# Two-layer modulated transformer with gated FFNs, convolution, pooling and local attention

A Trainium2 kernel in Tile, and a series of changes to it. Each change is traced through the code, then its result is given.

Each layer runs a gated FFN, a mixing block (convolution, pooling, windowed attention) and a second FFN over 512 tokens and 256 context tokens, kept as eight [128, 768] tiles; layer 1 uses the context in its first FFN and for keys and values, then drops it. Weights stream as 1024-column units: `nc.sync` loads a unit into a `stg` slot, ScalarE copies it to the high half of an `hl` tile, and VectorE's `w_rest` subtracts to form the low half, so each product with a unit's block is three F32R matmuls into PSUM. A Python event queue (`defer`, `adv`, `flush`), driven by modelled TensorE time in `self.t`, decides the order in which instructions are written. The block runs under `tc.manual_schedule()`, so each engine keeps its written order, while Tile adds the semaphores and holds back a tile's first write until a slot of its tag is released.

## The inputs

The reference program's inputs, by name, type and shape:

~~~text
x: float32 [1, 512, 1024]
c: float32 [1, 1024]
ctx: float32 [1, 256, 1024]
c_ctx: float32 [1024]
w_mod: float32 [2, 1024, 9216]
b_mod: float32 [2, 9216]
norm_g: float32 [2, 3, 1024]
ffn_w_in: float32 [2, 2, 1024, 5632]
ffn_w_out: float32 [2, 2, 2816, 1024]
w_in: float32 [2, 1024, 2560]
conv_w: float32 [2, 3, 256]
pool_w: float32 [2, 4, 64, 64]
pool_scale: float32 [2, 256]
rpb: float32 [2, 8, 15, 31]
w_out: float32 [2, 1024, 1024]
final_g: float32 [1024]
~~~

## The kernel

This version passes the check below.

~~~python
import heapq
import numpy as np
import concourse.bass as bass
from concourse import mybir
F32 = mybir.dt.float32
F32R = mybir.dt.float32r
AF = mybir.ActivationFunctionType
OP = mybir.AluOpType
AX = mybir.AxisListType
PSUM = bass.MemoryType.PSUM
DRAM = bass.MemoryType.DRAM
P = 128
D = 1024
KT = 8
NX = 512
NCTX = 256
T = NX + NCTX
NF = 22
DEPTH = 2
EPS = 1e-6
CHUNKS = [[0, 1]] + [list(range(2 + 4 * i, 6 + 4 * i)) for i in range(5)]
UNIT = 1024
FFN_UNITS = 66
MIX_UNITS = 20
LAYER_UNITS = 2 * FFN_UNITS + MIX_UNITS + 8
MIX_TILES = [None, 8, 12, 4, 0, 9, 13, 2, 6, None, 10, 14, 5, 1, 11, 15, 3, 7]
X, C = (0, 512, 0), (512, 256, 1)
XA, XB = (0, 256, 0), (256, 256, 0)
C_C, C_B, C_G, C_FG, C_CW, C_PS, C_PW = 0, 16, 160, 208, 216, 228, 232
NPAR = 232 + 512
K_ID, K_MASK, K_INV, K_EDGE = 0, 128, 224, 226
NCONST = 226 + 32
def flat(ap):
    return ap.rearrange("p a c -> p (a c)")
class Builder:
    NSTG, NHL, NG, NWM = 4, 6, 6, 3
    def __init__(self, tc, nc, ins, out):
        self.tc, self.nc, self.ins, self.out = tc, nc, ins, out
        self.cnt = 0
        self.t = self.base = 0.0
        self.events = []
        self.busy = False
        self.ready = set()
        self.sqs = {}
        self.sq_rest = None
        self.mod_done = set()
    def nm(self, s):
        self.cnt += 1
        return f"{s}_{self.cnt}"
    def bank(self):
        return self.psum.tile([P, 512], F32, tag="b", name=self.nm("b"))
    def tmp(self):
        return self.work.tile([P, 512], F32, tag="tmp", name=self.nm("tmp"))
    def small(self, n):
        return self.pers.tile([P, n], F32, tag="small", bufs=16, name=self.nm("sm"))
    def mixt(self, shape, tag, bufs, dt=F32):
        return self.mix.tile(shape, dt, tag=tag, bufs=bufs, name=self.nm(tag))
    def defer(self, us, fn, tag=None):
        self.cnt += 1
        heapq.heappush(self.events, (max(self.t, self.base) + us, self.cnt, tag, fn))
    def take(self, e):
        self.busy, busy = True, self.busy
        self.base, base = e[0], self.base
        e[3]()
        self.base, self.busy = base, busy
    def adv(self, cols):
        self.t += cols / 2400.0
        while not self.busy and self.events and self.events[0][0] <= self.t:
            self.take(heapq.heappop(self.events))
    def flush(self, until, *tags):
        while not until():
            e = min(x for x in self.events if x[2] in tags)
            self.events.remove(e)
            heapq.heapify(self.events)
            self.take(e)
    def flush_tag(self, tag, *more):
        self.flush(lambda: all(e[2] != tag for e in self.events), tag, *more)
    def flush_all(self):
        while self.events:
            self.take(heapq.heappop(self.events))
    def init_stream(self):
        order = []
        for l in range(DEPTH):
            b = l * LAYER_UNITS
            order += range(b, b + FFN_UNITS + MIX_UNITS)
            wo = list(range(b + FFN_UNITS + MIX_UNITS, b + FFN_UNITS + MIX_UNITS + 8))
            order += wo + wo
            order += range(b + FFN_UNITS + MIX_UNITS + 8, b + LAYER_UNITS)
        self.order = order
        self.w_dma = self.w_split = self.w_used = self.w_base = 0
        self.w_limit = 4
        self.stg, self.hl, self.w_low = {}, {}, {}
    def w_load(self, upto):
        while self.w_dma < min(upto, len(self.order)):
            t = self.pers.tile([P, UNIT], F32, tag="stg", bufs=self.NSTG, name=self.nm("stg"))
            self.nc.sync.dma_start(t, self.ins["w"][self.order[self.w_dma]])
            self.stg[self.w_dma] = t
            self.w_dma += 1
    def w_prep(self, upto):
        while self.w_split < min(upto, self.w_limit, len(self.order)):
            u = self.w_split
            self.w_load(u + 1)
            t = self.pers.tile([P, 2, 8, P], F32R, tag="hl", bufs=self.NHL, name=self.nm("hl"))
            self.nc.scalar.copy(flat(t[:, 0]), self.stg[u])
            self.hl[u] = self.w_low[u] = t
            self.w_split += 1
            self.defer(1.2, lambda u=u: self.w_rest(u), "low")
    def w_rest(self, u):
        if u in self.w_low:
            t = self.w_low.pop(u)
            self.nc.vector.tensor_tensor(flat(t[:, 1]), self.stg.pop(u), flat(t[:, 0]).bitcast(F32), OP.subtract)
            self.defer(1.0, lambda: self.w_load(u + 1 + self.NSTG), "load")
    def w_next(self, more=False):
        if not more:
            self.w_base = self.w_used
        u = self.w_used
        self.w_prep(max(self.w_base + self.NHL - 1, u + 1))
        for i in sorted(self.w_low):
            if i <= u:
                self.w_rest(i)
        self.w_used += 1
        return self.hl.pop(u)
    def w_free(self):
        self.w_base += 1
        self.w_prep(self.w_base + self.NHL - 1)
    def mm(self, w, b, xs, first, last):
        mm = self.nc.tensor.matmul
        whi, wlo = w[:, 0, b, :], w[:, 1, b, :]
        for o, hi, lo in xs:
            mm(o, whi, hi, start=first, stop=False)
            mm(o, whi, lo, start=False, stop=False)
        for o, hi, lo in xs:
            mm(o, wlo, hi, start=False, stop=last)
        self.adv(3 * sum(x[1].shape[-1] for x in xs))
    def mm3(self, o, a, b, first=True, last=True):
        mm = self.nc.tensor.matmul
        mm(o, a[0], b[0], start=first, stop=False)
        mm(o, a[0], b[1], start=False, stop=False)
        mm(o, a[1], b[0], start=False, stop=last)
        n = 1
        for d in b[0].shape[1:]:
            n *= d
        self.adv(3 * n)
    def transposes(self, ps, srcs):
        for i, a in enumerate(srcs):
            self.nc.tensor.transpose(ps[:, i * P:(i + 1) * P], a, self.ident)
        self.adv(260 * len(srcs))
    def split(self, hi, lo, src, wait=1.0, tag="split", after=None):
        self.nc.scalar.copy(hi, src)
        def low():
            self.nc.vector.tensor_tensor(lo, src, hi.bitcast(F32), OP.subtract)
            if after is not None:
                after()
        self.defer(wait, low, tag)
    def mod_put(self, l, c0, n, v, src):
        nc = self.nc
        dst = self.M[l][:, v, c0:c0 + n]
        b = C_B + l * 72 + c0
        slot = c0 // 8
        nc.vector.tensor_tensor(dst, src, self.par[:, b:b + n], OP.add)
        if slot % 3 == 1:
            g = C_G + (l * 3 + slot // 3) * 8 + c0 % 8
            nc.vector.scalar_tensor_tensor(out=dst, in0=dst, scalar=1.0, in1=self.par[:, g:g + n], op0=OP.add, op1=OP.mult)
        elif slot in (2, 8):
            nc.vector.tensor_scalar(dst, dst, 0.5, None, OP.mult)
        self.mod_done.add((l, c0))
    def mod_add(self, acc, k, src):
        for v in range(2):
            sc = self.sc[:, 2 * k + v: 2 * k + v + 1]
            if k == 0:
                self.nc.vector.tensor_scalar(acc[:, v], src, sc, None, OP.mult)
            else:
                self.nc.vector.scalar_tensor_tensor(out=acc[:, v], in0=src, scalar=sc, in1=acc[:, v], op0=OP.mult, op1=OP.add)
    def mod_fold(self, l, c0, n, acc):
        for v in range(2):
            ps = self.bank()
            self.transposes(ps, [acc[:, v, b * P:(b + 1) * P] for b in range(n)])
            r = self.small(4)[:, :n]
            self.nc.vector.tensor_reduce(r, ps[:, :n * P].rearrange("p (b c) -> p b c", b=n), axis=AX.X, op=OP.add)
            self.mod_put(l, c0, n, v, r)
    def mod_acc(self, n):
        return self.wm_pool.tile([P, 2, n * P], F32, tag="acc", bufs=1, name=self.nm("acc"))
    def mod_load(self, l, cb, kh):
        t = self.wm_pool.tile([P, 4, 512], F32, tag="wm", bufs=self.NWM, name=self.nm("wm"))
        self.nc.sync.dma_start(t, self.ins["wm"][l, cb, kh])
        return t
    def mod_chain(self, blocks, first=0, wait=8.0):
        if not blocks:
            return
        nxt = {}
        def block(i, w):
            l, cb = blocks[i]
            acc = self.mod_acc(4)
            more = i + 1 < len(blocks)
            step = 1.5 if i < first else 2.6
            def add(k):
                self.mod_add(acc, k, w[k // 4][:, k % 4, :])
                if k == 4 and more:
                    nxt[0] = self.mod_load(*blocks[i + 1], 0)
            def fold():
                self.mod_fold(l, cb * 4, 4, acc)
                if more:
                    nxt[1] = self.mod_load(*blocks[i + 1], 1)
                    w2 = dict(nxt)
                    self.defer(1.0, lambda: block(i + 1, w2), "mod")
            for k in range(KT):
                self.defer(k * step, lambda k=k: add(k), "mod")
            self.defer(KT * step + 3.0, fold, "mod")
        w = {kh: self.mod_load(*blocks[0], kh) for kh in range(2)}
        self.defer(wait, lambda: block(0, w), "mod")
    def mcol(self, l, v, slot, k):
        self.flush(lambda: any((l, slot * 8 + k - j) in self.mod_done for j in range(k % 4 + 1)), "mod")
        return self.M[l][:, v, slot * 8 + k: slot * 8 + k + 1]
    def sq_add(self, st, k):
        nc = self.nc
        c0, n, _ = st
        xs = self.x[k][:, c0:c0 + n]
        if k == 0:
            a = self.sqs[st] = self.work.tile([P, 512], F32, tag="sqs", bufs=2, name=self.nm("sqs"))
            nc.scalar.activation(a[:, :n], xs, AF.Square)
            return
        a = self.sqs[st]
        sq = self.tmp()
        nc.scalar.activation(sq[:, :n], xs, AF.Square)
        self.sq_flush()
        self.sq_rest = lambda: nc.vector.tensor_tensor(a[:, :n], a[:, :n], sq[:, :n], OP.add)
    def sq_flush(self):
        if self.sq_rest is not None:
            self.sq_rest()
            self.sq_rest = None
    def rstd(self, st):
        nc = self.nc
        nb = st[1] // P
        self.sq_flush()
        a = self.sqs.pop(st)
        ps = self.bank()
        self.transposes(ps, [a[:, b * P:(b + 1) * P] for b in range(nb)])
        ms, r, t = (self.small(4)[:, :nb] for _ in range(3))
        nc.vector.tensor_reduce(ms, ps[:, :nb * P].rearrange("p (b c) -> p b c", b=nb), axis=AX.X, op=OP.add)
        nc.vector.tensor_scalar(ms, ms, 1.0 / D, EPS, OP.mult, OP.add)
        nc.scalar.activation(t, ms, AF.Sqrt)
        nc.vector.reciprocal(r, t)
        nc.vector.tensor_tensor(t, r, r, OP.mult)
        nc.vector.tensor_tensor(t, t, ms, OP.mult)
        nc.vector.tensor_scalar(t, t, -0.5, 1.5, OP.mult, OP.add)
        nc.vector.tensor_tensor(r, r, t, OP.mult)
        return r
    def spread(self, st, r):
        bc = self.bank()
        self.transposes(bc, [r[:, b:b + 1].broadcast_to([P, P]) for b in range(st[1] // P)])
        return bc
    def norm_tile(self, l, i, st, bc, k):
        nc = self.nc
        c0, n, v = st
        a, sh = self.mcol(l, v, 3 * i + 1, k), self.mcol(l, v, 3 * i, k)
        t, hf = self.tmp()[:, :n], self.tmp()[:, :n]
        hi, lo = self.hhi[k][:, c0:c0 + n], self.hlo[k][:, c0:c0 + n]
        nc.vector.tensor_tensor(t, self.x[k][:, c0:c0 + n], bc[:, :n], OP.mult)
        nc.scalar.activation(hi, t, AF.Identity, bias=sh, scale=a)
        nc.gpsimd.tensor_scalar(hf, t, a, sh, OP.mult, OP.add)
        def rest():
            nc.vector.tensor_tensor(lo, hf, hi.bitcast(F32), OP.subtract)
            self.ready.add((st, k))
        return rest
    def with_rstd(self, st, then, wait):
        tag = ("norm", st)
        def first():
            r = self.rstd(st)
            self.defer(2.3, lambda: then(self.spread(st, r)), tag)
        self.defer(wait, first, tag)
    def norm(self, l, i, st, wait):
        self.ready -= {(st, k) for k in range(KT)}
        tag = ("norm", st)
        def tiles(bc, k, rest):
            more = self.norm_tile(l, i, st, bc, k) if k < KT else None
            if rest is not None:
                rest()
            if k < KT:
                self.defer(1.3 * st[1] / 512 if k else 0.0, lambda: tiles(bc, k + 1, more), tag)
        self.with_rstd(st, lambda bc: tiles(bc, 0, None), wait)
    def h(self, st, k):
        self.flush(lambda: (st, k) in self.ready, ("norm", st))
        c = slice(st[0], st[0] + st[1])
        return self.hhi[k][:, c], self.hlo[k][:, c]
    def gemm_group(self, st, tiles, ks, wof, src):
        ps = {t: self.bank()[:, :st[1]] for t in tiles}
        for ki, k in enumerate(ks):
            hi, lo = src(k)
            for t in tiles:
                w, b = wof(t, k)
                self.mm(w, b, [(ps[t], hi, lo)], ki == 0, ki == len(ks) - 1)
        return ps
    def gemm_last(self, l, slot, streams, ks, wget, src, then, skip=0, free=0):
        for si, st in enumerate(streams):
            for gr in ((0, 1, 2, 3), (4,), (5,), (6,), (7,)) if si == 0 else ((n,) for n in range(8)):
                if si == 0 and gr[0] < skip:
                    continue
                ps = self.gemm_group(st, gr, ks, wget(gr), lambda k: src(st, k))
                for n in gr:
                    self.x_update(l, slot, st, n, ps[n])
                    self.sq_add(st, n)
                if free and si == len(streams) - 1 and gr[-1] % free == free - 1:
                    self.w_free()
            then(st, self.W1 if si == 0 else self.W2)
    def x_update(self, l, slot, st, n, ps):
        c0, w, v = st
        xs = self.x[n][:, c0:c0 + w]
        self.nc.vector.scalar_tensor_tensor(out=xs, in0=ps, scalar=self.mcol(l, v, slot, n), in1=xs, op0=OP.mult, op1=OP.add)
    def gate(self, f, a_ps, b_ps, c0, n):
        nc = self.nc
        s = self.tmp()[:, :n]
        g = self.g[f]
        hi, lo = g[:, 0, c0:c0 + n], g[:, 1, c0:c0 + n]
        nc.scalar.activation(s, a_ps, AF.Silu)
        def prod():
            nc.vector.tensor_tensor(s, s, b_ps, OP.mult)
            self.defer(0.7, high, "gate")
        def high():
            nc.scalar.copy(hi, s)
            self.defer(0.7, low, "gate")
        def low():
            nc.vector.tensor_tensor(lo, s, hi.bitcast(F32), OP.subtract)
            self.g_cols[f] += n
        self.defer(0.6, prod, "gate")
    def joined(self, streams):
        return (X, C if C in streams else None)
    def ffn_in(self, f, streams):
        wa, wb = self.w_next(), self.w_next(True)
        _, part = self.joined(streams)
        bx = [self.bank() for _ in range(2)]
        bc = self.bank() if part else None
        for w, wt in enumerate((wa, wb)):
            for k in range(KT):
                xs = [(bx[w], self.hhi[k][:, :512], self.hlo[k][:, :512])]
                if part:
                    xs.append((bc[:, w * 256:(w + 1) * 256], self.hhi[k][:, 512:], self.hlo[k][:, 512:]))
                self.mm(wt, k, xs, k == 0, k == KT - 1)
        self.gate(f, bx[0], bx[1], 0, 512)
        if part:
            self.gate(f, bc[:, :256], bc[:, 256:], 512, 256)
    def ffn_in_first(self, fs, streams):
        ws = {}
        for f in fs:
            for w in (0, 1):
                ws[(f, w)] = self.w_next(len(ws) > 0)
        for st in streams:
            ps = self.gemm_group(st, list(ws), range(KT), lambda t, k: (ws[t], k), lambda k: self.h(st, k))
            for f in fs:
                self.gate(f, ps[(f, 0)], ps[(f, 1)], st[0], st[1])
    def ffn_out(self, l, slot, fs, streams, then=None):
        npu = 8 // len(fs)
        ws = []
        total = sum(s[1] for s in streams)
        def wof(n, f):
            if n // npu == len(ws):
                ws.append(self.w_next(then is not None and len(ws) > 0))
            return ws[n // npu], (n % npu) * len(fs) + fs.index(f)
        def src(st, f):
            self.flush(lambda: self.g_cols[f] == total, "gate")
            c = slice(st[0], st[0] + st[1])
            return self.g[f][:, 0, c], self.g[f][:, 1, c]
        if then is not None:
            self.gemm_last(l, slot, streams, fs, lambda gr: wof, src, then, free=npu)
            return
        full, part = self.joined(streams)
        for n in range(8):
            bx = self.bank()
            if part and n % 2 == 0:
                bc = self.bank()
            for fi, f in enumerate(fs):
                w, b = wof(n, f)
                xs = [(bx, *src(full, f))]
                if part:
                    xs.append((bc[:, n % 2 * 256:n % 2 * 256 + 256], *src(part, f)))
                self.mm(w, b, xs, fi == 0, fi == len(fs) - 1)
            self.x_update(l, slot, full, n, bx)
            if part and n % 2 == 1:
                for m in (n - 1, n):
                    self.x_update(l, slot, part, m, bc[:, m % 2 * 256:m % 2 * 256 + 256])
    def ffn(self, l, s, streams, mods, then, start=None):
        slot = 2 if s == 0 else 8
        self.g, self.g_cols = {}, dict.fromkeys(range(NF), 0)
        name = f"{l}{s}"
        with self.tc.tile_pool(name="wm" + name, bufs=1, reuse_waits="tile") as self.wm_pool, \
                self.tc.tile_pool(name="g" + name, bufs=1, reuse_waits="tile") as self.gpool:
            if start is not None:
                start()
            else:
                self.mod_chain(mods)
            pending = None
            for ci, fs in enumerate(CHUNKS):
                for f in fs:
                    self.g[f] = self.gpool.tile([P, 2, T], F32R, tag="g", bufs=self.NG, name=self.nm("g"))
                if ci == 0:
                    self.ffn_in_first(fs, streams)
                else:
                    for i, f in enumerate(fs):
                        self.ffn_in(f, streams)
                        if i == (1 if start is not None and ci == 1 else 0):
                            self.ffn_out(l, slot, pending, streams)
                pending = fs
            self.flush_tag("mod")
            self.ffn_out(l, slot, pending, streams, then)
    def project(self, w, streams, step=None):
        pieces = [(st, self.bank()[:, :st[1]]) for st in streams]
        for k in range(KT):
            self.mm(w, k, [(ps, *self.h(st, k)) for st, ps in pieces], k == 0, k == KT - 1)
            if step is not None:
                step(k)
        return pieces
    def values(self, half, w, tiles):
        nc = self.nc
        st = X if tiles[0] < 4 else C
        bs = [self.bank()[:, :256] for _ in tiles]
        for k in range(KT):
            self.h(st, k)
            wt = w[k // 4]
            ws = [flat(wt[:, i])[:, k % 4 * 256:k % 4 * 256 + 256] for i in range(2)]
            for t, o in zip(tiles, bs):
                c = slice(t * P, t * P + P)
                self.mm3(o, (self.hhi[k][:, c], self.hlo[k][:, c]), ws, k == 0, k == KT - 1)
        for b in range(0, len(tiles), 2):
            sb = self.tmp()
            for i in range(2):
                nc.scalar.copy(sb[:, i * 256:(i + 1) * 256], bs[b + i])
            rows = self.vd[tiles[b] * P:(tiles[b] + 2) * P, half * 256:(half + 1) * 256]
            nc.scalar.dma_start(rows.rearrange("(t p) n -> p t n", p=P), sb.rearrange("p (t n) -> p t n", t=2))
    def values_load(self, g):
        nc = self.nc
        vf = self.mixt([P, 10, P], "vf", 1)
        cols = slice(g * P, (g + 1) * P)
        rc = self.vd[0:512, cols].rearrange("(r c) n -> r c n", c=64)
        def load():
            for j in range(4):
                c = (0, 8, 24, 32)[j]
                for rg in range(2):
                    nc.scalar.dma_start(vf[:, 2 * j + rg, :], rc[4 * rg:4 * rg + 4, c:c + 32, :])
            nc.scalar.dma_start(vf[:, 8:10, :], self.vd[512:768, cols].rearrange("(t p) n -> p t n", p=P))
        self.defer(4.0 if g % 2 == 0 else 0.0, load, "attend")
        return vf
    def tables(self, l, g):
        es = []
        src = self.rpbd[l]
        for h in range(2):
            e = self.mixt([P, 512], "E", 2)
            ap = bass.AP(tensor=src.tensor, offset=src.offset + (2 * g + h) * 24 * 1024 + 7 * 64 + 15,
                         ap=[[1024 - 64, 8], [1024 - 1, 16], [1, 496]])
            self.nc.sync.dma_start(e[:, :496], ap)
            es.append(e.rearrange("p (r c) -> p r c", r=8))
        return es
    def qk(self, which, w, streams, dst):
        sc = 0.125 if which == "q" else 1.0
        for st, ps in self.project(w, streams):
            c = slice(st[0], st[0] + st[1])
            hi, lo = dst[0][:, c], dst[1][:, c]
            if which == "q":
                q = self.tmp()[:, :st[1]]
                if st is X:
                    self.nc.scalar.activation(q.rearrange("p (j r c) -> p r j c", j=4, r=8), ps.rearrange("p (r j c) -> p r j c", r=8, j=4),
                                              AF.Copy, scale=sc)
                else:
                    self.nc.scalar.activation(q, ps, AF.Copy, scale=sc)
                ps = q
            self.split(hi, lo, ps, tag="qk")
    def attend(self, l, g, kinds, step, vf, E):
        nc = self.nc
        q, k = self.q, self.k
        items = [(kind, h) for kind in kinds for h in range(2)]
        st, pts = {}, {}
        vhl = []
        def load_v():
            vhl.append(self.mixt([P, 2, 10, P], "vhl", 1, F32R))
            self.split(vhl[0][:, 0], vhl[0][:, 1], vf, 1.5, "attend")
        def scores(i):
            kind, h = items[i]
            r = slice(64 * h, 64 * h + 64)
            s = self.bank()
            if kind < 4:
                b0 = (0, 8, 24, 32)[kind]
                parts = [(lambda t: t[r, P * kind:P * kind + P],
                          lambda t: t[r, 0:512].rearrange("p (r c) -> p r c", c=64)[:, :, b0:b0 + 32]),
                         (lambda t: t[r, P * kind:P * kind + P], lambda t: t[r, 512:768])]
            else:
                parts = [(lambda t, u=u: t[r, 512 + u * P:512 + (u + 1) * P], lambda t: t[r, 512:768]) for u in range(2)]
            for j, (qf, kf) in enumerate(parts):
                self.mm3(s[:, j * 256:(j + 1) * 256], [qf(t) for t in q], [kf(t) for t in k])
            st[i] = s
        def soft(i):
            kind, h = items[i]
            s = st[i]
            p = self.mixt([P, 512], "p", self.NPB)
            m, nm, sm = self.small(2), self.small(2), self.small(2)
            if kind < 4:
                bt = self.mixt([P, 8, 32], "bt", 2)
                o, mk = (16, 8, 8, 0)[kind], (0, 1, 1, 2)[kind]
                mask = self.con[:, K_MASK + 32 * mk:K_MASK + 32 * mk + 32].unsqueeze(1).broadcast_to([P, 8, 32])
                nc.gpsimd.tensor_tensor(bt, E[h][:, :, o:o + 32], mask, OP.add)
                sl = p[:, 0:256]
                nc.vector.tensor_reduce(m[:, 1:2], s[:, 256:512], axis=AX.X, op=OP.max)
                nc.vector.tensor_tensor_reduce(out=sl, in0=s[:, 0:256], in1=flat(bt), scale=1.0,
                                               scalar=m[:, 1:2], op0=OP.add, op1=OP.max, accum_out=m[:, 0:1])
                nc.vector.tensor_scalar(nm[:, 0:1], m[:, 0:1], -1.0, None, OP.mult)
                nc.scalar.activation(p[:, 0:256], sl, AF.Exp, bias=nm[:, 0:1], accum_out=sm[:, 0:1])
                nc.scalar.activation(p[:, 256:512], s[:, 256:512], AF.Exp, bias=nm[:, 0:1], accum_out=sm[:, 1:2])
            else:
                nc.vector.tensor_reduce(nm, s.rearrange("p (u c) -> p u c", u=2), axis=AX.X, op=OP.max, negate=True)
                for u in range(2):
                    c = slice(u * 256, (u + 1) * 256)
                    nc.scalar.activation(p[:, c], s[:, c], AF.Exp, bias=nm[:, u:u + 1], accum_out=sm[:, u:u + 1])
            st[i] = (p, sm)
        def scale(i):
            kind, h = items[i]
            p, sm = st[i]
            m = self.small(2)
            if kind < 4:
                nc.vector.tensor_tensor(m[:, 1:2], sm[:, 0:1], sm[:, 1:2], OP.add)
                nc.vector.reciprocal(m[:, 0:1], m[:, 1:2])
                nc.vector.tensor_scalar(p, p, m[:, 0:1], None, OP.mult)
            else:
                nc.vector.reciprocal(m, sm)
                for u in range(2):
                    c = slice(u * 256, (u + 1) * 256)
                    nc.vector.tensor_scalar(p[:, c], p[:, c], m[:, u:u + 1], None, OP.mult)
            st[i] = p
        def flip(i):
            kind, h = items[i]
            p = st.pop(i)
            ps = self.bank()
            self.transposes(ps, [p[:, c * P:(c + 1) * P] for c in range(4)])
            if h == 0:
                pts[i // 2] = self.mixt([P, 2, 4, 2, P], "pt", 2, F32R)
            pt = pts[i // 2]
            if kind < 4:
                src = ps.rearrange("p (c n) -> p c n", c=4)
                hi, lo = pt[:, 0, :, h, :], pt[:, 1, :, h, :]
            else:
                src = ps.rearrange("p (u c n) -> p c u n", u=2, c=2)
                v = pt.rearrange("p s (c hh) u n -> p s c hh u n", c=2)
                hi, lo = v[:, 0, :, h], v[:, 1, :, h]
            self.defer(0.5, lambda: self.split(hi, lo, src, 0.8, "attend"), "attend")
        def apply(j):
            kind = items[2 * j][0]
            pt = pts.pop(j)
            o = self.bank()
            v = vhl[0]
            y = self.y_tile(4 + g)
            if kind < 4:
                for c in range(4):
                    t = 2 * kind + c if c < 2 else 6 + c
                    self.mm3(o[:, :256], (v[:, 0, t], v[:, 1, t]), [flat(pt[:, i, c]) for i in range(2)], c == 0, c == 3)
                for h in range(2):
                    r = slice(64 * h, 64 * h + 64)
                    nc.scalar.copy(y[r, 0:512].rearrange("p (r c) -> p r c", c=64)[:, :, 16 * kind:16 * kind + 16],
                                   o[r, h * P:(h + 1) * P].rearrange("p (r c) -> p r c", c=16))
            else:
                pv = pt.rearrange("p s (c hh) u n -> p s c (hh u n)", c=2)
                for c in range(2):
                    self.mm3(o, (v[:, 0, 8 + c], v[:, 1, 8 + c]), [pv[:, i, c] for i in range(2)], c == 0, c == 1)
                for h in range(2):
                    r = slice(64 * h, 64 * h + 64)
                    nc.scalar.copy(y[r, 512:768], o[r, h * 256:(h + 1) * 256])
        def begin(i):
            scores(i)
            self.defer(0.7, lambda: soft(i), "attend")
            self.defer(self.L1, lambda: scale(i), "attend")
            self.defer(self.L2, lambda: fold(i), "attend")
        def fold(i):
            flip(i)
            if i % 2 == 1:
                self.defer(self.L3, lambda: apply(i // 2), "attend")
        self.defer(self.LV if g % 2 == 0 else 0.0, load_v, "attend")
        for i in range(len(items)):
            self.defer(0.5 + i * step, lambda i=i: begin(i), "scores")
    def conv_in(self, streams):
        nc = self.nc
        z = self.mixt([P, 772], "z", 2)
        for c in (0, 513, 770):
            nc.vector.memset(z[:, c:c + 1], 0.0)
        for st, ps in self.project(self.w_next(), streams):
            p = 1 if st is X else 514
            nc.scalar.copy(z[:, p:p + st[1]], ps)
        for st, ps in self.project(self.w_next(), streams):
            p = 1 if st is X else 514
            nc.vector.tensor_tensor(z[:, p:p + st[1]], z[:, p:p + st[1]], ps, OP.mult)
        self.z = z
    def conv_out(self, l, j, streams):
        nc = self.nc
        z = self.z
        cw = [self.par[:, C_CW + (l * 2 + j) * 3 + i:C_CW + (l * 2 + j) * 3 + i + 1] for i in range(3)]
        n = 769 if len(streams) == 2 else 512
        u = self.mixt([P, 772], "z", 2)
        nc.vector.tensor_scalar(u[:, 1:1 + n], z[:, 1:1 + n], cw[1], None, OP.mult)
        for i in (0, 2):
            nc.vector.scalar_tensor_tensor(out=u[:, 1:1 + n], in0=z[:, i:i + n], scalar=cw[i], in1=u[:, 1:1 + n], op0=OP.mult, op1=OP.add)
        for st, ps in self.project(self.w_next(), streams):
            p = 1 if st is X else 514
            nc.vector.tensor_tensor(self.y_tile(j)[:, st[0]:st[0] + st[1]], u[:, p:p + st[1]], ps, OP.mult)
    def pool(self, l, j, streams, step=None):
        nc = self.nc
        inv = self.con[:, K_INV + j:K_INV + j + 1]
        edge = self.con[:, K_EDGE + 16 * j:K_EDGE + 16 * j + 16]
        pw = self.par[:, C_PW + (l * 2 + j) * P:C_PW + (l * 2 + j + 1) * P]
        psc = self.par[:, C_PS + l * 2 + j:C_PS + l * 2 + j + 1]
        def begin(st, ps):
            c0, n, _ = st
            W = n + 24
            a, b = (self.mixt([P, 544], "pl", 2) for _ in range(2))
            v = self.tmp()[:, :n]
            nc.vector.memset(a[:, 0:12], 0.0)
            nc.vector.memset(a[:, 12 + n:W], 0.0)
            nc.scalar.copy(a[:, 12:12 + n], ps)
            nc.scalar.copy(v, ps)
            tt, tc = nc.vector.tensor_tensor, nc.vector.tensor_copy
            lower, upper = slice(0, 64), slice(64, 128)
            steps = [lambda: tt(b[:, 1:W], a[:, 0:W - 1], a[:, 1:W], OP.add)]
            d = 1
            if j == 1:
                steps += [lambda: tt(a[:, 2:W - 1], b[:, 1:W - 2], b[:, 3:W], OP.add),
                          lambda: tt(b[:, 4:W - 3], a[:, 2:W - 5], a[:, 6:W - 1], OP.add)]
                d = 4
            def ends():
                tt(a[:, 12:20], a[:, 12:20], edge[:, 0:8], OP.mult)
                tt(a[:, 4 + n:12 + n], a[:, 4 + n:12 + n], edge[:, 8:16], OP.mult)
            def less():
                nc.vector.scalar_tensor_tensor(out=v, in0=a[:, 12:12 + n], scalar=inv, in1=v, op0=OP.mult, op1=OP.subtract)
            def last():
                o = self.bank()
                nc.tensor.matmul(o[:, :n], pw, v, start=True, stop=True)
                self.adv(4 * n)
                nc.scalar.activation(self.y_tile(2 + j)[:, c0:c0 + n], o[:, :n], AF.Copy, scale=psc)
            steps += [lambda: tc(a[lower, 12:12 + n], b[lower, 12:12 + n]),
                      lambda: tt(a[upper, 12:12 + n], b[upper, 12 - d:12 - d + n], b[upper, 12 + d:12 + d + n], OP.add),
                      ends, less]
            for i, f in enumerate(steps):
                self.defer(1.2 + i * 1.2, f, "pool")
            self.defer(2.5 + len(steps) * 1.2, last, "pool")
        for i, (st, ps) in enumerate(self.project(self.w_next(), streams, step)):
            self.defer(0.3 + 12.0 * i, lambda st=st, ps=ps: begin(st, ps), "pool")
    def mixing(self, l, want):
        nc = self.nc
        both = len(want) == 2
        step = self.STEP[0 if both else 1]
        kinds = [0, 1, 2, 3, 4] if both else [0, 1, 2, 3]
        cols = T if both else NX
        self.vd = self.dram.tile([T, 512], F32, tag="vd", name=self.nm("vd"))
        qt = lambda n: [self.mixt([P, T], f"{n}{i}", 1, F32R) for i in range(2)]
        vf = {}
        for g in range(4):
            if g == 0:
                wv = [self.w_next(), self.w_next(True)]
                self.values(0, wv, (0, 1, 2, 3))
                E = self.tables(l, 0)
                self.q, self.k = qt("q"), qt("k")
                wq, wk = self.w_next(True), self.w_next(True)
                self.qk("q", wq, [X], self.q)
                self.qk("k", wk, [X], self.k)
                self.values(0, wv, (4, 5))
                vf[0] = self.values_load(0)
                if both:
                    self.qk("q", wq, [C], self.q)
                self.qk("k", wk, [C], self.k)
                self.y = {}
                for i, k in enumerate((4, 0, 5, 6, 2, 7, 1, 3)):
                    self.defer(i * 3.0, lambda k=k: self.park(k, cols), "park")
                self.flush_tag("qk")
            else:
                if g == 2:
                    wv = [self.w_next(), self.w_next(True)]
                    self.values(1, wv, (0, 1, 2, 3))
                    self.values(1, wv, (4, 5))
                w = self.w_next()
                pieces = []
                self.flush_tag("scores", "attend")
                E = self.tables(l, g)
                vf[g] = self.values_load(g)
                q, k = qt("q"), qt("k")
                self.qk("q", w, want, q)
                self.qk("k", self.w_next(), [X, C], k)
                self.flush_tag("qk")
                self.flush_tag("attend")
                self.q, self.k = q, k
            self.attend(l, g, kinds, step, vf[g], E)
            if g % 2 == 0:
                self.conv_in(want)
            else:
                self.conv_out(l, g // 2, want)
                self.pool(l, g // 2, want, self.y_step(cols) if g == 3 else None)
    def park(self, k, cols):
        self.nc.sync.dma_start(self.xd[k, :, :cols], self.x[k][:, :cols])
        self.y[k] = self.xy.tile([P, T], F32, tag="xy", name=self.nm("y"))
    def y_tile(self, k):
        self.flush(lambda: k in self.y, "park")
        return self.y[k]
    def y_split(self, k):
        nc = self.nc
        cols = self.y_cols
        self.split(self.hhi[k][:, :cols], self.hlo[k][:, :cols], self.y[k][:, :cols], 1.0, ("y", k))
        x = self.xy.tile([P, T], F32, tag="xy", name=self.nm("x"))
        self.xs[k] = x
        self.defer(3.0, lambda: nc.sync.dma_start(x[:, :cols], self.xd[k, :, :cols]), "x")
    def y_step(self, cols):
        self.y_cols, self.xs = cols, {}
        def step(k):
            if k in (0, 1, 4, 5, 6):
                self.defer(1.0, lambda: self.y_split(k), ("y", k))
        return step
    def mix_out(self, l, streams, then):
        ws = {}
        def wget(gr):
            for n in gr:
                ws[n] = self.w_next(n > gr[0])
            return lambda n, k: (ws[n], k)
        def y(st, k):
            if k not in self.xs and k in (2, 3, 7):
                if k == 7:
                    self.flush_tag("scores", "attend")
                self.flush_tag("attend" if k == 7 else "pool")
                self.y_split(k)
            self.flush_tag(("y", k))
            c = slice(st[0], st[0] + st[1])
            return self.hhi[k][:, c], self.hlo[k][:, c]
        st = streams[0]
        ps = self.gemm_group(st, (0, 1, 2, 3), [0, 1, 4, 5, 6, 2, 3, 7], wget((0, 1, 2, 3)), lambda k: y(st, k))
        self.flush_tag("x")
        self.x = [self.xs[k] for k in range(KT)]
        for n in range(4):
            self.x_update(l, 5, st, n, ps[n])
            self.sq_add(st, n)
        self.gemm_last(l, 5, streams, range(KT), wget, y, then, skip=4)
    def start(self):
        nc = self.nc
        w = {}
        def load(*idx):
            for i in idx:
                w[i] = self.wm_pool.tile([P, 8, 256], F32, tag="wm", bufs=self.NWM, name=self.nm("wm"))
                nc.sync.dma_start(w[i], self.ins["wm0"][i])
        def products(i):
            ps = self.bank()
            for k in range(KT):
                nc.tensor.matmul(ps[:2, :256], self.sc[:, 2 * k: 2 * k + 2], w[i][:, k, :], start=(k == 0), stop=(k == KT - 1))
            return ps
        def columns(c0, ps):
            row = self.tmp()
            nc.scalar.copy(row[:2, :256], ps[:2, :256])
            pc = self.bank()
            for b in range(2):
                nc.tensor.transpose(pc[:, 2 * b: 2 * b + 2], row[:2, b * P:(b + 1) * P], self.ident[:2, :2])
            for v in range(2):
                self.mod_put(0, c0, 2, v, pc[:, v:4:2])
        def tiles(st, ks):
            rest = None
            for k in ks:
                more = self.norm_tile(0, 0, st, bc[st], k)
                if rest is not None:
                    rest()
                rest = more
            rest()
        load(0, 1)
        for k in range(KT):
            nc.sync.dma_start(self.x[k][:, :512], self.ins["x"][k, :, :512])
        self.w_load(self.NSTG)
        load(2)
        ps = [products(0), products(1)]
        for k in range(KT):
            self.sq_add(X, k)
        columns(0, ps[0])
        columns(8, ps[1])
        r = self.rstd(X)
        self.w_prep(4)
        bc = {X: self.spread(X, r)}
        load(3, 4)
        for k in range(KT):
            nc.sync.dma_start(self.x[k][:, 512:], self.ins["x"][k, :, 512:])
        tiles(X, (0, 1))
        def group(g):
            acc = self.mod_acc(2)
            for kk in range(KT):
                self.mod_add(acc, kk, w[2 * g][:, kk, :])
            ps = products(2 * g + 1)
            load(*((5, 6), (7,), ())[g - 1])
            columns(8 + 2 * g, ps)
            self.mod_fold(0, 2 * g, 2, acc)
            tiles(X, (2 * g, 2 * g + 1))
        def context():
            self.w_limit = len(self.order)
            self.w_prep(6)
            for k in range(KT):
                self.sq_add(C, k)
            bc[C] = self.spread(C, self.rstd(C))
            tiles(C, range(KT))
        for g in range(1, 4):
            self.defer(1.3 * g, lambda g=g: group(g), ("norm", X))
        self.defer(10.0, context, ("norm", C))
        self.defer(20.0, lambda: self.mod_chain([(0, cb) for cb in range(4, 18)], 2), "mod")
    def build(self):
        tc, nc = self.tc, self.nc
        self.NPB, self.L1, self.L2, self.L3, self.LV = 3, 3.5, 6.0, 4.0, 12.0
        self.W1, self.W2 = 1.5, 8.0
        self.STEP = (4.0, 3.6)
        self.mod_step = 1.5
        with tc.tile_pool(name="psum", bufs=8, space=PSUM, reuse_waits="tile") as self.psum, \
                tc.tile_pool(name="dram", bufs=1, space=DRAM) as self.dram, \
                tc.tile_pool(name="pers", bufs=1) as self.pers, \
                tc.tile_pool(name="xy", bufs=8) as self.xy, \
                tc.tile_pool(name="work", bufs=5, reuse_waits="tile") as self.work, \
                tc.manual_schedule():
            pers = self.pers
            self.par = pers.tile([P, NPAR], F32, name="par")
            self.con = pers.tile([P, NCONST], F32, name="con")
            nc.sync.dma_start(self.par, self.ins["par"])
            nc.sync.dma_start(self.con, self.ins["con"])
            self.ident = self.con[:, K_ID:K_ID + P]
            self.sc = pers.tile([P, 16], F32, name="sc")
            nc.scalar.activation(self.sc, self.par[:, C_C:C_C + 16], AF.Silu)
            self.M = [pers.tile([P, 2, 72], F32, name=f"M{l}") for l in range(DEPTH)]
            self.hhi = [pers.tile([P, T], F32R, name=f"hhi{k}") for k in range(KT)]
            self.hlo = [pers.tile([P, T], F32R, name=f"hlo{k}") for k in range(KT)]
            self.rpbd = [self.dram.tile([8, 24, 1024], F32, name=f"rpbd{l}") for l in range(DEPTH)]
            self.xd = self.dram.tile([KT, P, T], F32, name="xd")
            self.x = [self.xy.tile([P, T], F32, tag="xy", name=self.nm("x")) for _ in range(KT)]
            self.init_stream()
            for l in range(DEPTH):
                first = [(0, cb) for cb in range(4, 18)] if l == 0 else [(1, cb) for cb in range(8, 18)]
                self.ffn(l, 0, [X, C], first, lambda *a: self.norm(l, 1, *a), self.start if l == 0 else None)
                if l == 0:
                    for ll in range(DEPTH):
                        nc.sync.dma_start(self.rpbd[ll], self.ins["rpb"][ll].unsqueeze(1).broadcast_to([8, 24, 1024]))
                post = [X, C] if l == 0 else [XA, XB]
                with tc.tile_pool(name=f"mix{l}", bufs=1, reuse_waits="tile") as self.mix:
                    self.mixing(l, [X, C] if l == 0 else [X])
                    self.mix_out(l, post, lambda *a: self.norm(l, 2, *a))
                second = [(1, cb) for cb in range(8)] if l == 0 else []
                self.ffn(l, 1, post, second, (lambda *a: self.norm(1, 0, *a)) if l == 0 else self.finish)
            self.flush_all()
    def finish(self, st, wait):
        nc = self.nc
        c0, n, _ = st
        def last(bc):
            for k in range(KT):
                o = self.tmp()[:, :n]
                fg = self.par[:, C_FG + k:C_FG + k + 1]
                nc.vector.scalar_tensor_tensor(out=o, in0=self.x[k][:, c0:c0 + n], scalar=fg, in1=bc[:, :n], op0=OP.mult, op1=OP.mult)
                nc.sync.dma_start(self.out[k, :, c0:c0 + n], o)
        self.with_rstd(st, last, wait)
def _weights(ffn_w_in, ffn_w_out, w_in, w_out):
    units = []
    def ffn(l, s):
        a = ffn_w_in[l, s].reshape(KT, P, 2, NF, P).transpose(3, 2, 1, 0, 4).reshape(NF, 2, P, UNIT)
        b = ffn_w_out[l, s].reshape(NF, P, 8, P)
        pend = None
        def outs(fs):
            c = b[fs].transpose(1, 2, 0, 3).reshape(P, -1, UNIT)
            units.extend(c[:, i] for i in range(c.shape[1]))
        for ci, fs in enumerate(CHUNKS):
            for i, f in enumerate(fs):
                units.extend(a[f])
                if i == (1 if l == s == 0 and ci == 1 else 0) and pend is not None:
                    outs(pend)
            pend = fs
        outs(pend)
    for l in range(DEPTH):
        ffn(l, 0)
        w = w_in[l].reshape(KT, P, 20, P)
        v = 0
        for t in MIX_TILES:
            if t is None:
                vs = w[:, :, 16 + 2 * v:18 + 2 * v].reshape(2, 4, P, 2 * P).transpose(0, 2, 1, 3).reshape(2, P, UNIT)
                units.extend(vs)
                v += 1
            else:
                units.append(w[:, :, t].transpose(1, 0, 2).reshape(P, UNIT))
        w = w_out[l].reshape(KT, P, 8, P)
        for n in range(8):
            units.append(w[:, :, n].transpose(1, 0, 2).reshape(P, UNIT))
        ffn(l, 1)
    return np.stack(units)
def _columns(a):
    return np.ascontiguousarray(a.reshape(-1, P).T)
def _params(c, c_ctx, b_mod, norm_g, final_g, conv_w, pool_scale, pool_w):
    par = np.zeros((P, NPAR), np.float32)
    par[:, 0:16:2] = _columns(c[0])
    par[:, 1:16:2] = _columns(c_ctx)
    par[:, C_B:C_B + 144] = _columns(b_mod)
    par[:, C_G:C_G + 48] = _columns(norm_g)
    par[:, C_FG:C_FG + 8] = _columns(final_g)
    par[:, C_CW:C_CW + 12] = _columns(conv_w.reshape(DEPTH, 3, 2, P).transpose(0, 2, 1, 3))
    par[:, C_PS:C_PS + 4] = _columns(pool_scale)
    pw = par[:, C_PW:C_PW + 512].reshape(P, 4, P)
    for l in range(DEPTH):
        for g in range(4):
            r = slice(64 * (g % 2), 64 * (g % 2) + 64)
            pw[r, l * 2 + g // 2, r] = pool_w[l, g]
    par[:, C_PW:C_PW + 512] = pw.reshape(P, 512)
    return par
def _constants():
    con = np.zeros((P, NCONST), np.float32)
    con[:, K_ID:K_ID + P] = np.eye(P, dtype=np.float32)
    qc = np.arange(P)[:, None] % 16
    i = np.arange(32)[None, :]
    for m, lo in enumerate((np.maximum(qc - 8, 0), qc, np.minimum(qc + 8, 16))):
        con[:, K_MASK + 32 * m:K_MASK + 32 * m + 32] = np.where((i >= lo) & (i < lo + 16), 0.0, -1e30)
    for j in range(2):
        for half in range(2):
            w = (2, 4, 8, 16)[2 * j + half]
            r = slice(64 * half, 64 * half + 64)
            con[r, K_INV + j] = 1.0 / w
            left, right = w // 2, w - 1 - w // 2
            for e in range(8):
                con[r, K_EDGE + 16 * j + e] = w / (right + min(left, e) + 1)
                con[r, K_EDGE + 16 * j + 8 + e] = w / (left + min(right, 7 - e) + 1)
    return con
def kernel(x, c, ctx, c_ctx, w_mod, b_mod, norm_g, ffn_w_in, ffn_w_out, w_in, conv_w, pool_w, pool_scale, rpb, w_out, final_g):
    import concourse.bacc as bacc
    import concourse.tile as tile
    from concourse.bass_utils import run_bass_kernel_spmd
    x, c, ctx, c_ctx, w_mod, b_mod, norm_g, ffn_w_in, ffn_w_out, w_in, conv_w, pool_w, pool_scale, rpb, w_out, final_g = (
        np.asarray(a) for a in (x, c, ctx, c_ctx, w_mod, b_mod, norm_g, ffn_w_in, ffn_w_out, w_in, conv_w, pool_w, pool_scale,
                                rpb, w_out, final_g))
    rp = np.zeros((DEPTH, 8, 16, 64), np.float32)
    rp[:, :, :15, 16:47] = rpb
    host = {
        "x": np.concatenate([x[0], ctx[0]]).T.reshape(KT, P, T),
        "w": _weights(ffn_w_in, ffn_w_out, w_in, w_out),
        "wm": w_mod.reshape(DEPTH, 2, 4, P, 18, 512).transpose(0, 4, 1, 3, 2, 5),
        "wm0": w_mod[0, :, :2048].reshape(KT, P, 2, 4, 256).transpose(3, 2, 1, 0, 4).reshape(8, P, KT, 256),
        "par": _params(c, c_ctx, b_mod, norm_g, final_g, conv_w, pool_scale, pool_w),
        "con": _constants(),
        "rpb": rp.reshape(DEPTH, 8, 1024),
    }
    nc = bacc.Bacc("TRN2", target_bir_lowering=False, num_devices=1, dynamic_dma_scratch_size=1024)
    arrays, ins = {}, {}
    for n, a in host.items():
        a = np.ascontiguousarray(a)
        arrays[f"in_{n}_dram"] = a
        ins[n] = nc.dram_tensor(f"in_{n}_dram", a.shape, mybir.dt.from_np(a.dtype), kind="ExternalInput").ap()
    out = nc.dram_tensor("out_0_dram", (KT, P, NX), F32, kind="ExternalOutput").ap()
    with tile.TileContext(nc) as tc:
        Builder(tc, nc, ins, out).build()
    r = run_bass_kernel_spmd(nc, [arrays], core_ids=[0])
    return np.ascontiguousarray(r.results[0]["out_0_dram"].reshape(D, NX).T).reshape(1, NX, D)
~~~

## The check

Each version is built for the chip and then run in the instruction-level simulator with its race detector on. The run must end, and the outputs must be finite and agree with the reference within bounds. A version can fail by a data race (a PSUM bank conflict among them), a semaphore race, a deadlock, NaN or inf, wrong values, a read of memory that it has not written, or a refusal by the build. The simulator fills memory that was never written with NaN and refuses most reads of bytes that still belong to an earlier tile. Tile gives a tile its slot at its first write; tiles of one tag take their slots in the order in which the code first writes them, while other ready work may be reordered; a deadlock over slots is found when the kernel is built.

## Change 1, to the kernel above

~~~diff
--- before.py
+++ after.py
@@ -527,38 +527,34 @@
             p = st.pop(i)
             ps = self.bank()
             self.transposes(ps, [p[:, c * P:(c + 1) * P] for c in range(4)])
+            pt = pts[i] = self.mixt([P, 512], "pt", 3)
+            if kind < 4:
+                src, dst = ps, pt
+            else:
+                src = ps.rearrange("p (u c n) -> p c u n", u=2, c=2)
+                dst = pt.rearrange("p (c u n) -> p c u n", u=2, c=2)
             if h == 0:
-                pts[i // 2] = self.mixt([P, 2, 4, 2, P], "pt", 2, F32R)
-            pt = pts[i // 2]
-            if kind < 4:
-                src = ps.rearrange("p (c n) -> p c n", c=4)
-                hi, lo = pt[:, 0, :, h, :], pt[:, 1, :, h, :]
-            else:
-                src = ps.rearrange("p (u c n) -> p c u n", u=2, c=2)
-                v = pt.rearrange("p s (c hh) u n -> p s c hh u n", c=2)
-                hi, lo = v[:, 0, :, h], v[:, 1, :, h]
-            self.defer(0.5, lambda: self.split(hi, lo, src, 0.8, "attend"), "attend")
+                self.defer(0.5, lambda: nc.scalar.copy(dst, src), "attend")
+            else:
+                self.defer(0.5, lambda: nc.vector.tensor_copy(dst, src), "attend")
         def apply(j):
             kind = items[2 * j][0]
-            pt = pts.pop(j)
+            pt = [pts.pop(2 * j + h) for h in range(2)]
             o = self.bank()
-            v = vhl[0]
             y = self.y_tile(4 + g)
+            n = 4 if kind < 4 else 2
+            w = 512 // n
+            for h in range(2):
+                r = slice(64 * h, 64 * h + 64)
+                for c in range(n):
+                    t = (2 * kind + c if c < 2 else 6 + c) if kind < 4 else 8 + c
+                    nc.tensor.matmul(o[r, :w], vf[:, t, r], pt[h][:, c * w:(c + 1) * w], start=c == 0, stop=c == n - 1)
+            self.adv(2600)
             if kind < 4:
-                for c in range(4):
-                    t = 2 * kind + c if c < 2 else 6 + c
-                    self.mm3(o[:, :256], (v[:, 0, t], v[:, 1, t]), [flat(pt[:, i, c]) for i in range(2)], c == 0, c == 3)
-                for h in range(2):
-                    r = slice(64 * h, 64 * h + 64)
-                    nc.scalar.copy(y[r, 0:512].rearrange("p (r c) -> p r c", c=64)[:, :, 16 * kind:16 * kind + 16],
-                                   o[r, h * P:(h + 1) * P].rearrange("p (r c) -> p r c", c=16))
-            else:
-                pv = pt.rearrange("p s (c hh) u n -> p s c (hh u n)", c=2)
-                for c in range(2):
-                    self.mm3(o, (v[:, 0, 8 + c], v[:, 1, 8 + c]), [pv[:, i, c] for i in range(2)], c == 0, c == 1)
-                for h in range(2):
-                    r = slice(64 * h, 64 * h + 64)
-                    nc.scalar.copy(y[r, 512:768], o[r, h * 256:(h + 1) * 256])
+                nc.scalar.copy(y[:, 0:512].rearrange("p (r c) -> p r c", c=64)[:, :, 16 * kind:16 * kind + 16],
+                               o[:, :P].rearrange("p (r c) -> p r c", c=16))
+            else:
+                nc.scalar.copy(y[:, 512:768], o[:, :256])
         def begin(i):
             scores(i)
             self.defer(0.7, lambda: soft(i), "attend")
~~~

In `attend`, the transposed probabilities are kept as one F32 `pt` tile per head, and `apply` multiplies them in plain F32 with `vf` directly, each head into its own 64 partitions of `o`. Two things are to be checked: whether the two heads' accumulation groups in `o` stay independent of each other, and whether every `apply` of a group reads `vf` before `values_load` writes the next group's tile.

In `apply`, head 0 writes `o[r, :w]` on partitions 0–63 and head 1 on 64–127. The Trainium skill's PSUM page says a group's first matmul clears written-bits only in its bank and the 32-partition quadrants it writes: quadrants 0–1 for head 0, 2–3 for head 1. The two groups stay independent.

`vf` has one slot, and `apply` now reads it. In layer 0, group 0's `begin(9)` falls due at 36.5 µs. `self.flush_tag("scores", "attend")` stops right after it, leaving `fold(8)` (38.5) pending. Counting `conv_in` and all scores, transposes and applies, `self.t` has moved at most 31.5 µs. Group 1's `load`, deferred 0.0, is therefore written at the first `adv` inside `self.qk("q", w, want, q)`, ahead of `fold(8)`.

On ACT, `load`'s first `nc.scalar.dma_start` waits for group 0's `vf` slot. That slot waits for `apply(4)` on PE, which reads `pt[8]`. `pt[8]` is written by `nc.scalar.copy(dst, src)`, behind that DMA on ACT. The circle is closed, and nothing later on ACT can issue.

Verdict: it deadlocks.

Result: the version deadlocked.

~~~text
DeadlockException: Deadlock detected!
Tile bt_1357_6282 (needed by I-6283, InstTensorTensor from kernel.py::497) is waiting for a slot of tag 'bt' of pool 'mix0' (bufs=2); all of that tag's slots are held by bt_1329_6180, bt_1340_6229.
Tile vf_1266_5971 (needed by I-5985, InstDMACopy from kernel.py::437) is waiting for a slot of tag 'vf' of pool 'mix0' (bufs=1); all of that tag's slots are held by vf_1077_5460.
Tile stg_1293_6092 (needed by I-6093, InstDMACopy from kernel.py::96) is waiting for a slot of tag 'stg' of pool 'pers' (bufs=4); all of that tag's slots are held by stg_1130_5586, stg_1131_5588, stg_1174_5719, stg_1275_6006.
If the tiles on a line above must be live at the same time, raise bufs= for their tag or give some of them another tag.
  line 933, in kernel: with tile.TileContext(nc) as tc:
~~~

## Change 2, to the kernel above

~~~diff
--- before.py
+++ after.py
@@ -33,7 +33,7 @@
 def flat(ap):
     return ap.rearrange("p a c -> p (a c)")
 class Builder:
-    NSTG, NHL, NG, NWM = 4, 6, 6, 3
+    NSTG, NHL, NG, NWM = 3, 6, 6, 3
     def __init__(self, tc, nc, ins, out):
         self.tc, self.nc, self.ins, self.out = tc, nc, ins, out
         self.cnt = 0
@@ -88,7 +88,6 @@
             order += range(b + FFN_UNITS + MIX_UNITS + 8, b + LAYER_UNITS)
         self.order = order
         self.w_dma = self.w_split = self.w_used = self.w_base = 0
-        self.w_limit = 4
         self.stg, self.hl, self.w_low = {}, {}, {}
     def w_load(self, upto):
         while self.w_dma < min(upto, len(self.order)):
@@ -97,7 +96,7 @@
             self.stg[self.w_dma] = t
             self.w_dma += 1
     def w_prep(self, upto):
-        while self.w_split < min(upto, self.w_limit, len(self.order)):
+        while self.w_split < min(upto, len(self.order)):
             u = self.w_split
             self.w_load(u + 1)
             t = self.pers.tile([P, 2, 8, P], F32R, tag="hl", bufs=self.NHL, name=self.nm("hl"))
@@ -184,7 +183,7 @@
         t = self.wm_pool.tile([P, 4, 512], F32, tag="wm", bufs=self.NWM, name=self.nm("wm"))
         self.nc.sync.dma_start(t, self.ins["wm"][l, cb, kh])
         return t
-    def mod_chain(self, blocks, first=0, wait=8.0):
+    def mod_chain(self, blocks, step=1.5, wait=8.0):
         if not blocks:
             return
         nxt = {}
@@ -192,7 +191,6 @@
             l, cb = blocks[i]
             acc = self.mod_acc(4)
             more = i + 1 < len(blocks)
-            step = 1.5 if i < first else 2.6
             def add(k):
                 self.mod_add(acc, k, w[k // 4][:, k % 4, :])
                 if k == 4 and more:
@@ -495,7 +493,7 @@
                 o, mk = (16, 8, 8, 0)[kind], (0, 1, 1, 2)[kind]
                 mask = self.con[:, K_MASK + 32 * mk:K_MASK + 32 * mk + 32].unsqueeze(1).broadcast_to([P, 8, 32])
                 nc.gpsimd.tensor_tensor(bt, E[h][:, :, o:o + 32], mask, OP.add)
-                sl = p[:, 0:256]
+                sl = self.mixt([P, 256], "sl", 2)
                 nc.vector.tensor_reduce(m[:, 1:2], s[:, 256:512], axis=AX.X, op=OP.max)
                 nc.vector.tensor_tensor_reduce(out=sl, in0=s[:, 0:256], in1=flat(bt), scale=1.0,
                                                scalar=m[:, 1:2], op0=OP.add, op1=OP.max, accum_out=m[:, 0:1])
@@ -734,12 +732,10 @@
             for i in idx:
                 w[i] = self.wm_pool.tile([P, 8, 256], F32, tag="wm", bufs=self.NWM, name=self.nm("wm"))
                 nc.sync.dma_start(w[i], self.ins["wm0"][i])
-        def products(i):
+        def tensor(c0, w):
             ps = self.bank()
             for k in range(KT):
-                nc.tensor.matmul(ps[:2, :256], self.sc[:, 2 * k: 2 * k + 2], w[i][:, k, :], start=(k == 0), stop=(k == KT - 1))
-            return ps
-        def columns(c0, ps):
+                nc.tensor.matmul(ps[:2, :256], self.sc[:, 2 * k: 2 * k + 2], w[:, k, :], start=(k == 0), stop=(k == KT - 1))
             row = self.tmp()
             nc.scalar.copy(row[:2, :256], ps[:2, :256])
             pc = self.bank()
@@ -747,51 +743,46 @@
                 nc.tensor.transpose(pc[:, 2 * b: 2 * b + 2], row[:2, b * P:(b + 1) * P], self.ident[:2, :2])
             for v in range(2):
                 self.mod_put(0, c0, 2, v, pc[:, v:4:2])
-        def tiles(st, ks):
-            rest = None
-            for k in ks:
-                more = self.norm_tile(0, 0, st, bc[st], k)
-                if rest is not None:
-                    rest()
-                rest = more
-            rest()
         load(0, 1)
         for k in range(KT):
             nc.sync.dma_start(self.x[k][:, :512], self.ins["x"][k, :, :512])
         self.w_load(self.NSTG)
         load(2)
-        ps = [products(0), products(1)]
+        tensor(0, w[0])
+        tensor(8, w[1])
+        load(3)
+        for k in range(KT):
+            nc.sync.dma_start(self.x[k][:, 512:], self.ins["x"][k, :, 512:])
         for k in range(KT):
             self.sq_add(X, k)
-        columns(0, ps[0])
-        columns(8, ps[1])
-        r = self.rstd(X)
-        self.w_prep(4)
-        bc = {X: self.spread(X, r)}
-        load(3, 4)
-        for k in range(KT):
-            nc.sync.dma_start(self.x[k][:, 512:], self.ins["x"][k, :, 512:])
-        tiles(X, (0, 1))
-        def group(g):
-            acc = self.mod_acc(2)
-            for kk in range(KT):
-                self.mod_add(acc, kk, w[2 * g][:, kk, :])
-            ps = products(2 * g + 1)
-            load(*((5, 6), (7,), ())[g - 1])
-            columns(8 + 2 * g, ps)
-            self.mod_fold(0, 2 * g, 2, acc)
-            tiles(X, (2 * g, 2 * g + 1))
-        def context():
-            self.w_limit = len(self.order)
-            self.w_prep(6)
+        bc = {X: self.spread(X, self.rstd(X))}
+        rest = [self.norm_tile(0, 0, X, bc[X], k) for k in range(2)]
+        for f in rest:
+            f()
+        load(4)
+        def pre(st, k):
+            if st is X and k % 2 == 1 and k < 7:
+                g = (k + 1) // 2
+                acc = self.mod_acc(2)
+                for kk in range(KT):
+                    self.mod_add(acc, kk, w[2 * g][:, kk, :])
+                tensor(8 + 2 * g, w[2 * g + 1])
+                load(*((5, 6), (7,), ())[g - 1])
+                self.mod_fold(0, 2 * g, 2, acc)
+                rest = [self.norm_tile(0, 0, X, bc[X], kk) for kk in (k + 1, k + 2)]
+                for f in rest:
+                    f()
+                if k == 5:
+                    self.mod_chain([(0, cb) for cb in range(4, 18)], 1.3, 0.0)
+                if k == 3:
+                    for kk in range(KT):
+                        self.sq_add(C, kk)
+                    bc[C] = self.spread(C, self.rstd(C))
+            elif st is C:
+                self.norm_tile(0, 0, C, bc[C], k)()
+        for st in (X, C):
             for k in range(KT):
-                self.sq_add(C, k)
-            bc[C] = self.spread(C, self.rstd(C))
-            tiles(C, range(KT))
-        for g in range(1, 4):
-            self.defer(1.3 * g, lambda g=g: group(g), ("norm", X))
-        self.defer(10.0, context, ("norm", C))
-        self.defer(20.0, lambda: self.mod_chain([(0, cb) for cb in range(4, 18)], 2), "mod")
+                self.defer(0.0, lambda st=st, k=k: pre(st, k), ("norm", st))
     def build(self):
         tc, nc = self.tc, self.nc
         self.NPB, self.L1, self.L2, self.L3, self.LV = 3, 3.5, 6.0, 4.0, 12.0
@@ -854,7 +845,7 @@
         for ci, fs in enumerate(CHUNKS):
             for i, f in enumerate(fs):
                 units.extend(a[f])
-                if i == (1 if l == s == 0 and ci == 1 else 0) and pend is not None:
+                if i == 0 and pend is not None:
                     outs(pend)
             pend = fs
         outs(pend)
~~~

The change sets `NSTG` to 3, removes `w_limit`, restructures `start` and the `mod_chain` pacing, gives `sl` its own tile, and edits the unit order in `_weights`. Two things are to be checked: whether the order in which `_weights` packs units equals the order in which `ffn` consumes them, and whether each `stg` slot is released by `w_rest` without waiting on the load that reuses it.

`ffn(0, 0)` receives `self.start`, so its test `if i == (1 if start is not None and ci == 1 else 0):` places the first `ffn_out` after the second `ffn_in` of chunk 1. Units are consumed as 0–3 for f 0 and 1, 4–5 for f 2, 6–7 for f 3, and 8–9 for `ffn_out` of [0, 1]. `_weights` now tests `if i == 0 and pend is not None:` and packs f 2 at 4–5, the output weights of [0, 1] at 6–7, and f 3 at 8–9. Units 6–9 are exchanged: f 3's gate multiplies output weights, and `ffn_out` adds products of input weights into every `x` tile. All units are 128 by 1024, so no shape objects.

`start` fills three `stg` slots. The first `w_next` writes copies 0–4, where loads 3 and 4 need the slots of units 0 and 1. `w_rest(0)` and `w_rest(1)` follow on VectorE. They read copies that precede copy 3, behind VectorE work written before any copy. Those two slots are released without loads 3 and 4, and the exchanged units corrupt the residual stream.

Verdict: it gives wrong values.

Result: the version gave wrong values.

~~~text
output 0 (1, 512, 1024): relative error 1.049e+00 (under 2e-2 is asked for); farthest at (0, 175, 95): 47.97842788696289 for -52.634342193603516
~~~

## Change 3, to the kernel above

~~~diff
--- before.py
+++ after.py
@@ -33,7 +33,7 @@
 def flat(ap):
     return ap.rearrange("p a c -> p (a c)")
 class Builder:
-    NSTG, NHL, NG, NWM = 4, 6, 6, 3
+    NSTG, NHL, NG, NWM = 3, 6, 6, 3
     def __init__(self, tc, nc, ins, out):
         self.tc, self.nc, self.ins, self.out = tc, nc, ins, out
         self.cnt = 0
~~~

The change lowers `NSTG` from 4 to 3, so weight units pass through three `stg` staging slots. Two things are to be checked: whether `w_rest(0)` can run without waiting on work queued behind the fourth unit's copy when `start` calls `w_prep(4)`, and whether the four-unit advances of `w_next` in `mixing` and `mix_out` release `stg` slots in an order that lets every load proceed.

`self.w_load(self.NSTG)` in `start` fills all three slots with units 0–2. `self.w_prep(4)` writes copies 0–2 on ScalarE, then unit 3's load, which needs unit 0's slot, then copy 3. That slot is also read by `w_rest(0)`, deferred 1.2 µs. The `spread` that follows advances only 1,040 columns, 0.43 µs, so `w_rest(0)` is not yet written.

`tiles(X, (0, 1))` comes next. Its `nc.scalar.activation(hi, t, AF.Identity, bias=sh, scale=a)` stands behind copy 3, and its `nc.vector.tensor_tensor(lo, hf, hi.bitcast(F32), OP.subtract)` reads that `hi`. The first `w_next` writes `w_rest(0)` only after this subtract on VectorE. Both queues are strict FIFO by the Trainium skill's PSUM page. Load 3 waits for slot 0, slot 0 for `w_rest(0)`, that for the `lo` subtract, that for `hi`, that for copy 3, and copy 3 for load 3.

The four-unit advances in `mixing` and `mix_out` use units from 66 on. `w_load` issues every unit in order on `nc.sync`, so those loads stand behind load 3 and never start.

Verdict: it deadlocks.

Result: the version deadlocked.

~~~text
DeadlockException: Deadlock detected!
Tile stg_39_211 (needed by I-212, InstDMACopy from kernel.py::96) is waiting for a slot of tag 'stg' of pool 'pers' (bufs=3); all of that tag's slots are held by stg_11_124, stg_12_126, stg_13_128.
If the tiles on a line above must be live at the same time, raise bufs= for their tag or give some of them another tag.
  line 937, in kernel: with tile.TileContext(nc) as tc:
~~~

## Change 4, to the kernel above

~~~diff
--- before.py
+++ after.py
@@ -88,7 +88,6 @@
             order += range(b + FFN_UNITS + MIX_UNITS + 8, b + LAYER_UNITS)
         self.order = order
         self.w_dma = self.w_split = self.w_used = self.w_base = 0
-        self.w_limit = 4
         self.stg, self.hl, self.w_low = {}, {}, {}
     def w_load(self, upto):
         while self.w_dma < min(upto, len(self.order)):
@@ -97,7 +96,7 @@
             self.stg[self.w_dma] = t
             self.w_dma += 1
     def w_prep(self, upto):
-        while self.w_split < min(upto, self.w_limit, len(self.order)):
+        while self.w_split < min(upto, len(self.order)):
             u = self.w_split
             self.w_load(u + 1)
             t = self.pers.tile([P, 2, 8, P], F32R, tag="hl", bufs=self.NHL, name=self.nm("hl"))
~~~

The change removes the initial `w_limit` of four units, so `w_prep` is bounded only by its argument and the length of `order`. Two things are to be checked: whether the `stg` slot that unit 4 takes in the first `w_next` is freed by a `w_rest(0)` that does not depend on that unit, and whether `hl` has a free slot for every unit split before `ffn_in_first` multiplies.

`start` loads units 0–3 into four `stg` slots and `self.w_prep(4)` splits them. The `spread` after it advances 0.43 µs, less than the 1.2 µs of `w_rest`, so no slot is released yet. The first `w_next` calls `w_prep` with 5 and now writes unit 4's load, which needs slot 0, and copy 4 on ScalarE. Its loop over `sorted(self.w_low)` then writes `w_rest(0)`. That subtract reads `stg` 0 and the result of copy 0. VectorE work ahead of it, the `lo` subtracts of `tiles(X, (0, 1))` included, reads ScalarE results written before copy 4. Nothing in that chain needs unit 4, so slot 0 is released and load 4 proceeds.

`hl` has six slots. The other three `w_next` calls of `ffn_in_first` pass `True`, so `w_base` stays 0 and the bound stays 5: five tiles are held. `context` calls `self.w_prep(6)` and takes the sixth. Unit 6 is split only in the next `ffn_in`, written after the matmuls that read units 0–3, whose slots those matmuls release.

Verdict: it passes the check.

Result: the version passed the check.
